# A change to a kernel

A Trainium2 kernel in raw Bass. Each change is traced through the code before it is run; then its result is given, and at the end why.

## The inputs

From the reference program:

~~~python
D_MODEL = 1024
BATCH = 1
SEQ = 256
DEPTH = 2
D_MIX = D_MODEL
HEAD_DIM = 64
A_HEADS = 6
A_DIM = A_HEADS * HEAD_DIM
IDX_HEADS = 4
IDX_DIM = 64
TOPK_MAX = 256
Q_BLOCK = 128
B_HEADS = 6
B_DK = 64
B_DV = 64
B_DIM = B_HEADS * B_DV
HGRN_CHUNK = 64
C_GROUPS = 4
C_DIM = D_MIX - A_DIM - B_DIM
C_GROUP_DIM = C_DIM // C_GROUPS
C_CHUNK = 128
ROPE_THETA = 10000.0
F_DENSE = 2816
N_EXPERTS = 8
TOP_K = 2
F_EXPERT = 3584
N_DENSE = (DEPTH + 1) // 2
N_MOE = DEPTH // 2
EPS = 1e-6
IN_WIDTHS = (A_DIM, HEAD_DIM, HEAD_DIM, IDX_HEADS * IDX_DIM, IDX_DIM, IDX_HEADS, B_HEADS * B_DK, B_HEADS * B_DK, B_HEADS * B_DV, B_HEADS * B_DV, 2 * C_DIM)
IN_DIM = sum(IN_WIDTHS)
N_HEADS = 16
HEAD_DIM_2 = D_MODEL // N_HEADS
HD = N_HEADS * HEAD_DIM_2
ROT_DIM = HEAD_DIM_2 // 4
ROPE_THETA_2 = 500000.0
N_KV_GROUPS = 2
HEADS_PER_GROUP = N_HEADS // N_KV_GROUPS
CMP_LEN = 32
CMP_STRIDE = 16
CMP_HIDDEN = 256
SLC_LEN = 64
SLC_TOPK = 16
WIN = 512
D_FF = 2816
CONV_W = 3
RMS_EPS = 1e-6
def setup_inputs(seed=0):
    out = dict(first_inputs(seed))
    for name, value in second_inputs(seed + 1).items():
        if name != "x":
            out[name + "_2"] = value
    return out
def setup_inputs(seed=0):
    import zlib
    import numpy as np
    out = dict(_drawn_inputs(seed))
    spreads = {}
    factors = {'hgrn_out_norm': 5.776,
     'gmlp_vnorm_g': 6.969,
     'gmlp_vnorm_b': 5.397,
     'gmlp_b_s': 8.0,
     'a_norm_2': 4.771,
     'a_b_f_2': 2.905,
     'a_q_gain_2': 8.0,
     'a_k_gain_2': 7.431,
     'kv_norm_2': 8.0,
     'kc_pe_2': 8.0,
     'vc_pe_2': 62.87,
     'kc_gain_2': 22.422,
     'ks_gain_2': 8.0,
     'kw_gain_2': 8.0,
     'b_norm_2': 8.0,
     'b_b_gate_2': 47.689,
     'b_q_gain_2': 8.0,
     'f_norm_2': 2.732,
     'f_conv_b_2': 5.722}
    for name, (base, spread) in spreads.items():
        noise = np.random.default_rng([zlib.crc32(name.encode()), seed]).standard_normal(out[name].shape)
        drawn = base * np.exp(spread * noise) if base else spread * noise
        out[name] = __import__('jax').numpy.asarray(drawn.astype(out[name].dtype))
    for name, factor in factors.items():
        out[name] = (out[name] * factor).astype(out[name].dtype)
    return out
~~~

## The kernel

This version passes the check below. Parts that the changes do not touch are left out, as marked.

~~~python
from contextlib import ExitStack, contextmanager
import numpy as np
import concourse.bass as bass
from concourse import mybir
F32 = mybir.dt.float32
F32R = mybir.dt.float32r
I32 = mybir.dt.int32
U32 = mybir.dt.uint32
ALU = mybir.AluOpType
ACT = mybir.ActivationFunctionType
AX = mybir.AxisListType
P = 128
D = 1024
KC = D // P
T = 256
TB = T // P
HD = 64
# ... lines 18 to 22 left out
B_HEADS = 6
BD = B_HEADS * HD
# ... lines 25 to 34 left out
FG = 512
NT = FG // P
DG = 256
RAW = 6
HI = 4
SLOT = 2048
# ... lines 41 to 83 left out
    def __init__(self, parts, count, lead=0):
        self.lead = lead
        self.parts, self.nth, self.first, self.last, self._at = [], [], [], [], []
# ... lines 87 to 105 left out
class Counts:
    def __init__(self, eng):
        self.eng, self.waited, self.signalled, self.turns = eng, {}, {}, []
    def _value(self, count, sem):
        for i, rates in self.turns:
            if sem in rates:
                count = i * rates[sem] + count
        return count
    def got(self, sem, k=1):
        self.waited[sem] = self.waited.get(sem, 0) + k
        return self._value(self.waited[sem], sem)
    def sent(self, sem, k=1):
        self.signalled[sem] = self.signalled.get(sem, 0) + k
        return self._value(self.signalled[sem], sem)
    @contextmanager
    def loop(self, n, rates):
        before = (dict(self.waited), dict(self.signalled))
# ... lines 123 to 126 left out
        for now, was in zip((self.waited, self.signalled), before):
            for sem, count in list(now.items()):
                one = count - was.get(sem, 0)
                assert one in (0, rates.get(sem, 0)), (sem.name, one, rates.get(sem, 0))
                now[sem] += one * (n - 1)
def build(nc, a, consts, out):
    with ExitStack() as ctx:
        def semaphore(name):
            return ctx.enter_context(nc.semaphore(name))
# ... lines 136 to 138 left out
        class Routed:
            def __init__(self, of):
                self.picked = semaphore(f"{of}_picked")
                self.gathered = semaphore(f"{of}_gathered")
                self.xg_hi_ready = semaphore(f"{of}_xg_hi_ready")
                self.xg_ready = semaphore(f"{of}_xg_ready")
                self.back_tr = semaphore(f"{of}_back_tr")
                self.back_sb = semaphore(f"{of}_back_sb")
                self.silu_done = semaphore(f"{of}_silu_done")
                self.act_rows = semaphore(f"{of}_act_rows")
                self.act_tr = semaphore(f"{of}_act_tr")
                self.act_hi = semaphore(f"{of}_act_hi")
                self.act_cols = semaphore(f"{of}_act_cols")
                self.out_sb = semaphore(f"{of}_out_sb")
                self.scattered = semaphore(f"{of}_scattered")
                self.taken = semaphore(f"{of}_taken")
        overflow_pass, main_pass = Routed("over"), Routed("main")
        raw_full = [semaphore(f"raw_full{r}") for r in range(RAW)]
# ... lines 157 to 163 stand in the diff
        conv_free = semaphore("conv_free")
        cmp_free = semaphore("cmp_free")
        w_used = semaphore("w_used")
# ... lines 167 to 187 left out
        cond_ready = semaphore("cond_ready")
# ... lines 189 to 231 left out
        cond_cols = semaphore("cond_cols")
# ... lines 233 to 257 left out
        ld_mod = semaphore("ld_mod")
# ... lines 259 to 264 left out
        with nc.sbuf_tensor("raw", [P, RAW, SLOT], F32) as raw:
            pass
        w_lo = sb("w_lo", [P, RAW, SLOT], F32R)
        w_hi = sb("w_hi", [P, HI, SLOT], F32R)
# ... lines 269 to 274 left out
        mix = sb("mix", [P, TB, D])
# ... lines 276 to 278 left out
        arena = sb("arena", [P, 11520])
        ps = ctx.enter_context(nc.psum_tensor("ps", [P, 8, 512], F32))
        ident = const[:, C_ID:C_ID + P]
        ones = const[:, C_M01 + P:C_M01 + 2 * P]
# ... lines 283 to 287 left out
        class Cut:
            def __init__(self, t, at=0):
                self.t, self.at = t, at
            def __call__(self, size_, rows=P, **dims):
                s = self.t[0:rows, self.at:self.at + size_]
                self.at += size_
                assert self.at <= self.t.shape[1], self.at
                if dims:
                    keys = list(dims)
                    s = s.rearrange(f"p ({' '.join(keys)} rest_) -> p {' '.join(keys)} rest_", **dims)
                return s
# ... lines 299 to 328 left out
        condT = sm(8)
# ... lines 330 to 344 left out
        ar.at = a1
        h_QK = ar(1536)
        h_W = ar(1536, i=2)
# ... lines 348 to 354 stand in the diff
        h_lb = Cut(arena, a1 + 6144)(768, b=2)
        h_t3 = Cut(arena, a1 + 5376)(768, b=2)
        h_O = Cut(arena, a1)(768, b=2)
        h_sq = Cut(arena, a1 + 768)(768, b=2)
        h_sg = Cut(arena, a1 + 1536)(768, b=2)
        ar.at = a1 + 3072
# ... lines 361 to 364 left out
        ar.at = 0
# ... lines 366 to 376 left out
        ar.at = b2 + 2048
# ... lines 378 to 381 left out
        ar.at = b2
# ... lines 383 to 386 left out
        ar.at = b2
# ... lines 388 to 415 left out
        count = {"all": 0, "scored": 0, "outs": 0}
# ... lines 417 to 434 left out
        ar.at = a1
# ... lines 436 to 458 left out
        def linear_slots(w, n):
            got = []
            for f0 in range(0, n, FG):
                nf = min(FG, n - f0)
                nk = KC if nf <= FG // 2 else KC // 2
                got += [(nk, nf, rows(w, c, nk, f0, nf)) for c in range(0, KC, nk)]
            return got
        block = ctx.enter_context(nc.Block())
# ... lines 467 to 474 stand in the diff
            s["fa_out"] = linear_slots(a["a_w_out_2"][0], D)
            s["kv"] = linear_slots(a["kv_w_2"], KV_DIM)
# ... lines 477 to 479 left out
            s["nsa_in"] = linear_slots(a["b_w_in_2"][0], NSA_DIM)
            s["nsa_out"] = linear_slots(a["b_w_out_2"][0], D)
# ... lines 482 to 488 stand in the diff
        LAST = len(GROUPS) - 1
# ... lines 490 to 493 left out
        LEN, BASE = [], {}
        for name in ORDER:
            BASE[name] = len(LEN)
            if name in SL:
                LEN += [nk * nf for nk, nf, _ in SL[name]]
            elif name in ("over", "moe"):
                LEN += [SLOT] * MOE_SLOTS
# ... lines 501 to 519 stand in the diff
                for g in range(N_GROUPS):
                    load(rows(wg, 0, KC, g * DG, DG), KC, DG)
                    load(rows(wu, 0, KC, g * DG, DG), KC, DG)
                    if g:
                        down(g - 1)
                down(N_GROUPS - 1)
# ... lines 526 to 537 left out
            for name in ORDER:
# ... lines 539 to 543 left out
                elif name == "over":
                    sp.wait_ge(overflow_known, 1)
                    more_than_128 = sp.value_load(overflow[0:1, 0:1], min_val=0, max_val=1)
                    with sp.If(more_than_128 > 0):
# ... lines 548 to 554 stand in the diff
                elif name == "moe":
                    experts()
                else:
# ... lines 558 to 564 stand in the diff
        @block.gpsimd
        def _(pool):
            counts = Counts(pool)
            got, sent = counts.got, counts.sent
            def load(dst, src, sem, **how):
                pool.dma_start(dst, src, **how).then_inc(sem, 16)
            load(const[:, :], consts, ld_const)
            load(X[:, :, :], a["x"][0].rearrange("(b p) n -> p b n", p=P), ld_x)
            load(cond_rows, a["c"][0].rearrange("(k p) -> k p", p=P), ld_first)
            load(posi[:, 0:2], a["positions"][0].rearrange("(b p) -> p b", p=P), ld_first,
                 allow_slow_non_contiguous=True)
            load(router, a["moe_w_router"][0].rearrange("(c p) e -> p c e", p=P), ld_first)
# ... lines 577 to 589 stand in the diff
                    gain_row(a["g_norm_mix"][l])
                if l:
                    pool.wait_ge(lp_free, got(lp_free))
# ... lines 593 to 606 stand in the diff
                load(dst, a[name][0].partition_broadcast(P), ld_lp)
            for dst, name in ((ksg, "ks_gain_2"), (kwg, "kw_gain_2"), (kcg, "kc_gain_2")):
                load(dst, a[name].partition_broadcast(P), ld_lp)
            load(bgate, a["b_b_gate_2"][0].partition_broadcast(P), ld_lp)
# ... lines 611 to 631 left out
        def _(act):
            counts = Counts(act)
            got, sent = counts.got, counts.sent
# ... lines 635 to 642 stand in the diff
                n[0] += 1
            def upto(k):
                while n[0] <= min(k, stop[0] - 1):
                    split()
            def linear(name):
                upto(BASE[name] + len(SL[name]) - 1 + HI - 1)
            def experts(to, base):
                def silu(i, k):
                    act.wait_ge(w_used, k + 1)
                    if i:
                        act.wait_ge(to.act_rows, got(to.act_rows))
                    act.activation(e_gate, ps[:, 0, :], ACT.Silu).then_inc(to.silu_done, 1)
                def act_high():
                    act.wait_ge(to.act_tr, got(to.act_tr))
                    act.activation(aT_hi[:, :, 0:P], ps[:, 2, :].rearrange("p (j t) -> p j t", j=NT),
                                   ACT.Copy).then_inc(to.act_hi, 1)
                def gathered_high(e):
                    x0 = e % 2 * P
                    act.wait_ge(to.gathered, got(to.gathered))
                    for k in range(2):
                        act.activation(xT_hi[:, 4 * k:4 * k + 4, x0:x0 + P],
                                       ps[:, 6 + k, :].rearrange("p (c t) -> p c t", c=4),
                                       ACT.Copy).then_inc(to.xg_hi_ready, 1)
                def back_columns():
                    act.wait_ge(to.back_tr, got(to.back_tr))
                    act.activation(backT, ps[:, 3, 0:T], ACT.Copy).then_inc(to.back_sb, 1)
                def expert_rows(k):
                    act.wait_ge(w_used, k + 1)
                    act.activation(e_out.rearrange("p (k n) -> p k n", k=2), ps[:, 4:6, :],
                                   ACT.Copy).then_inc(to.out_sb, 1)
                upto(base + 1)
                gathered_high(0)
                for i, (e, g) in enumerate(GROUPS):
# ... lines 676 to 683 left out
                    if g == 4:
                        upto(k + 5 + HI - 1)
                        back_columns()
                        if e + 1 < N_EXPERTS:
# ... lines 688 to 693 stand in the diff
            def to_columns(first=0, bank=0):
                for k in range(first // 2, 4):
                    c = max(first, 2 * k)
                    act.wait_ge(tr_psum, got(tr_psum))
                    act.activation(xT_hi[:, c:2 * k + 2, :],
                                   ps[:, bank + k, :].rearrange("p (k t) -> p k t", k=2)[:, c - 2 * k:2, :],
                                   ACT.Copy).then_inc(xT_hi_ready, 1)
            def square_sums(src):
                for b in range(TB):
                    act.activation(H[:, b, :], src[:, b, :], ACT.Square, accum_out=sumsq[:, b:b + 1]).then_inc(sumsq_ready, 1)
# ... lines 704 to 707 left out
            def norm():
                act.wait_ge(x_ready, got(x_ready))
                square_sums(X)
                root(rstd)
                to_columns()
            def attend(at, bufs, Ts, places_of, heads=()):
# ... lines 714 to 723 left out
                def copies(i):
# ... lines 725 to 728 left out
                    if kind == "heads":
                        dst, last_use = next(heads)
# ... lines 731 to 759 left out
            def dense(name, conv):
                for g in range(N_GROUPS):
                    k = BASE[name] + gate_slot(g)
                    upto(k + 1 + HI - 1)
                    h = g % 2 * 512
                    if conv:
                        act.wait_ge(conv_done, got(conv_done))
                        gate = cgate[:, h:h + 512]
                    else:
                        act.wait_ge(w_used, k + 1)
                        gate = ps[:, g % 2 * 2, :]
                    act.activation(act_g[:, h:h + 512], gate, ACT.Silu).then_inc(silu_done, 1)
                    if g >= 2:
                        act.wait_ge(w_used, BASE[name] + gate_slot(g - 1) + 3)
                    act.wait_ge(act_prod, got(act_prod))
                    act.activation(aT_hi[:, h // T:h // T + 2, :], act_f[:, h:h + 512].rearrange("p (j t) -> p j t", j=2),
                                   ACT.Copy).then_inc(act_hi, 1)
                upto(BASE[name] + 3 * N_GROUPS - 1 + HI - 1)
# ... lines 778 to 784 left out
            rotary_sines()
            def cond_columns():
# ... lines 787 to 795 stand in the diff
                attend(dsa[l], att_bufs, att_T, dsa_places)
                if l:
# ... lines 798 to 815 left out
                act.activation(h_kk, z[:, :, BF:BF + BD], ACT.Sigmoid, scale=-1.0).then_inc(kk_sig, 1)
                act.wait_ge(rec_tr, got(rec_tr))
                act.activation(h_QK, ps[:, 5:8, :].rearrange("p k n -> p (k n)"), ACT.Copy).then_inc(rec_cols, 1)
# ... lines 819 to 824 left out
                act.activation(h_sg, z[:, :, BG:BG + BD], ACT.Silu).then_inc(gate_silu, 1)
# ... lines 826 to 828 left out
                act.wait_ge(ws_tr, got(ws_tr))
                act.activation(wsT.rearrange("p g n -> p (g n)"), ps[:, 0, :], ACT.Copy).then_inc(ws_sb, 1)
# ... lines 831 to 842 stand in the diff
                        act.activation(ew[:, 1:2], ew[:, 0:1], ACT.Exp).then_inc(gate_exp, 1)
                    act.wait_ge(overflow_known, 1)
                    more_than_128 = act.value_load(overflow[0:1, 0:1], min_val=0, max_val=1)
                    stop[0] = BASE["moe"]
                    with act.If(more_than_128 > 0):
                        experts(overflow_pass, BASE["over"])
                    with act.Else():
                        act.wait_ge(w_hi_ready, ROUTED)
                        act.sem_inc(w_hi_ready, MOE_SLOTS)
                        act.wait_ge(w_hi_ready, ROUTED + MOE_SLOTS)
# ... lines 853 to 895 left out
            act.activation(zn[:, :, D:NSA_DIM], zn[:, :, D:NSA_DIM], ACT.Sigmoid).then_inc(gates_sig, 1)
            linear("kc")
            root(stat_a)
            for i in range(2):
                act.wait_ge(w_used, BASE["kc"] + 2 * i + 2)
                act.activation(hid[i], ps[0:2 * N_CMP, (6, 4)[i], 0:256], ACT.Gelu_apprx_tanh).then_inc(hid_sb, 1)
            for i in range(2):
                act.wait_ge(hid_tr, got(hid_tr))
                act.activation(hidT[i], ps[:, (7, 5)[i], 0:64].rearrange("p (c n) -> p c n", c=2)[:, :, 0:2 * N_CMP],
                               ACT.Copy).then_inc(hid_cols, 1)
# ... lines 906 to 908 left out
            act.activation(kcT[:, :, 0:N_CMP], ps[:, 1, 0:32].rearrange("p (g n) -> p g n", g=2)[:, :, 0:N_CMP],
                           ACT.Copy).then_inc(kc_sb, 1)
# ... lines 911 to 914 left out
        def _(pe):
# ... lines 916 to 918 left out
            def slot(nk):
# ... lines 920 to 927 stand in the diff
                return pe.matmul(out_, ll, rh, start=False, stop=stop)
            def linear(name, blocks=TB, cond=False, between={}):
                f = gi = 0
                slots = SL[name]
                i = 0
                while i < len(slots):
                    nk, nf, _ = slots[i]
                    per = KC // nk
                    if gi >= 2:
                        pe.wait_ge(lin_evac, got(lin_evac))
                    for part in range(per):
                        hi, lo = slot(nk)
                        for k in range(nk):
                            c = part * nk + k
                            for b in range(blocks):
                                if cond:
                                    xh, xl = (x[:, c // 2, c % 2 * P:c % 2 * P + P] for x in (xT_hi, xT_lo))
                                else:
                                    xh, xl = (x[:, c, b * P:(b + 1) * P] for x in (xT_hi, xT_lo))
                                last = three(ps[:, 2 * (gi % 2) + b, 0:nf], xh, xl, hi[:, k, :], lo[:, k, :],
                                             c == 0, c == KC - 1)
                        last.then_inc(w_used, 1)
                    if gi in between:
                        between[gi]()
                    i += per
                    gi += 1
                got(lin_evac, min(2, gi))
# ... lines 955 to 963 left out
            def attend(at, bufs, Ts, ops):
# ... lines 965 to 1022 left out
                for k in range(n + 4):
                    if at.lead <= k - 3 < n:
                        transposed(k - 3)
                    if k < n and at.parts[k][0] != "heads":
                        scores(k)
# ... lines 1028 to 1034 stand in the diff
                        for c in range(KC):
                            last = three(ps[:, g % 2 * 2 + m, j * T:(j + 1) * T], hi[:, c, j * P:(j + 1) * P],
                                         lo[:, c, j * P:(j + 1) * P], xT_hi[:, c, :], xT_lo[:, c, :],
                                         c == 0, c == KC - 1)
                    last.then_inc(w_used, 1)
                def down(g):
                    pe.wait_ge(act_ready, got(act_ready))
                    hi, lo = slot(2)
                    for k in range(2):
                        j = g % 2 * 2 + k
                        for b in range(TB):
                            for half in range(2):
                                last = three(ps[:, 4 + 2 * b + half, :], aT_hi[:, j, b * P:(b + 1) * P],
                                             aT_lo[:, j, b * P:(b + 1) * P], hi[:, k, half * 512:(half + 1) * 512],
                                             lo[:, k, half * 512:(half + 1) * 512], g == 0 and k == 0,
                                             g == N_GROUPS - 1 and k == 1)
                    last.then_inc(w_used, 1)
                for g in range(N_GROUPS):
                    for m in range(2):
# ... lines 1054 to 1059 stand in the diff
                    x0 = e % 2 * P
                    hi, lo = slot(4)
                    for k in range(4):
                        c = 4 * part + k
                        last = three(ps[:, bank, :], xT_hi[:, c, x0:x0 + P], xT_lo[:, c, x0:x0 + P], hi[:, k, :],
                                     lo[:, k, :], c == 0, c == KC - 1)
                    last.then_inc(w_used, 1)
                def hidden_columns():
                    pe.wait_ge(to.act_rows, got(to.act_rows))
                    for j in range(NT):
                        last = pe.transpose(ps[:, 2, j * P:(j + 1) * P], e_act[:, j * P:(j + 1) * P], ident)
                    last.then_inc(to.act_tr, 1)
                def down(g):
                    pe.wait_ge(to.act_cols, got(to.act_cols))
                    for part in range(2):
# ... lines 1075 to 1082 left out
                        last.then_inc(w_used, 1)
# ... lines 1084 to 1095 left out
                def scatter(e, b):
# ... lines 1097 to 1104 left out
                    last.then_inc(to.scattered, 1)
                pe.wait_ge(to.picked, got(to.picked))
                gather(0)
                for i, (e, g) in enumerate(GROUPS):
                    if g == 0:
                        pe.wait_ge(to.xg_ready, got(to.xg_ready, 2))
                    if i:
                        pe.wait_ge(to.silu_done, got(to.silu_done))
# ... lines 1113 to 1124 left out
                    if g == 4:
                        pe.wait_ge(to.picked, got(to.picked))
                        back_columns()
# ... lines 1128 to 1133 stand in the diff
                pe.wait_ge(to.taken, 2 * N_EXPERTS)
            pe.wait_ge(ld_const, 16)
# ... lines 1136 to 1143 stand in the diff
                pe.wait_ge(heads_ready, got(heads_ready))
                for i, col in enumerate([AQ, AQ + P, AQ + 2 * P, None, IQ, IQ + P, None]):
                    for b in range(TB):
                        x = k_twice[:, i // 4, b].rearrange("p s d -> p (s d)") if col is None else z[:, b, col:col + P]
# ... lines 1148 to 1179 left out
                def products(level):
                    W = h_W[:, level % 2, :]
                    bank = 4 + 2 * (level % 2)
# ... lines 1183 to 1224 left out
                for b in range(TB):
                    for g in range(C_GROUPS):
                        c = CU + C_DIM + g * HD
                        last = pe.matmul(ps[:, 2 + b, g * HD:(g + 1) * HD], wsT[:, g, :], z[:, b, c:c + HD],
# ... lines 1229 to 1240 stand in the diff
                            for x in (xT_hi, xT_lo):
                                last = pe.matmul(ps[:, 4, b * 8:b * 8 + 8], x[:, c, b * P:(b + 1) * P].bitcast(F32),
                                                 router[:, c, :], start=c == 0 and x is xT_hi,
# ... lines 1244 to 1251 left out
                    pe.matmul(ps[:, 5, 16:24], ones, chosen[:, 1, :], start=False, stop=True).then_inc(places, 1)
# ... lines 1253 to 1256 left out
                    with pe.Else():
                        pe.wait_ge(w_used, ROUTED)
                        pe.sem_inc(w_used, MOE_SLOTS)
                        pe.wait_ge(w_used, ROUTED + MOE_SLOTS)
# ... lines 1261 to 1364 left out
        def _(dve):
# ... lines 1366 to 1368 left out
            stop = [ROUTED]
# ... lines 1370 to 1376 stand in the diff
                while n[0] <= min(k, stop[0] - 1):
                    split()
            def step(ins):
                ins.then_inc(dve_step, 1)
                dve.wait_ge(dve_step, sent(dve_step))
# ... lines 1382 to 1390 left out
            def linear(name, evac, between={}):
                f = gi = i = 0
                slots = SL[name]
                while i < len(slots):
                    nk, nf, _ = slots[i]
                    per = KC // nk
                    upto(BASE[name] + i + per - 1 + 2)
                    dve.wait_ge(w_used, BASE[name] + i + per)
                    evac(gi, 2 * (gi % 2), f, nf)
                    if gi in between:
                        between[gi]()
                    f += nf
                    i += per
                    gi += 1
# ... lines 1405 to 1411 left out
            def inv_root(o, x, width, overlapped=None):
# ... lines 1413 to 1415 left out
                if overlapped:
# ... lines 1417 to 1429 stand in the diff
                    stt(H[:, b, :], X[:, b, :], rstd[:, b:b + 1], scale, ALU.mult, ALU.mult)
                    if adaptive:
# ... lines 1432 to 1437 stand in the diff
                    step(dve.tensor_copy(z[:, 0, f:f + nf], ps[:, bank, 0:nf]))
                    dve.tensor_copy(z[:, 1, f:f + nf], ps[:, bank + 1, 0:nf]).then_inc(lin_evac, 1)
                    dve.wait_ge(lin_evac, sent(lin_evac))
                return evac
            def into_residual(gate):
                def evac(gi, bank, f, nf):
                    for b in range(TB):
# ... lines 1445 to 1447 left out
                        else:
                            tt(X[:, b, f:f + nf], X[:, b, f:f + nf], ps[:, bank + b, 0:nf], ALU.add)
                    beat().then_inc(lin_evac, 1)
                    dve.wait_ge(lin_evac, sent(lin_evac))
# ... lines 1452 to 1459 stand in the diff
                dve.wait_ge(cond_cols, sent(cond_cols))
                mods[0] += 16
                dve.wait_ge(ld_mod, mods[0])
                flat = arena[:, 0:3 * D]
                def evac(gi, bank, f, nf):
                    dve.tensor_tensor(flat[:, f:f + nf], flat[:, f:f + nf], ps[:, bank, 0:nf], ALU.add).then_inc(lin_evac, 1)
                    dve.wait_ge(lin_evac, sent(lin_evac))
                linear(name, evac)
            def beat():
                return dve.tensor_copy(tick[:, 1:2], tick[:, 0:1])
# ... lines 1470 to 1492 left out
            def attend(at, bufs, places_of, ops):
# ... lines 1494 to 1509 left out
                def scaled(i):
# ... lines 1511 to 1513 left out
                    total, inverse = rowsum[:, s % 4, 0:nh], rinv[:, s % 4, 0:nh]
# ... lines 1515 to 1550 left out
            def dense(name, conv):
                for g in range(N_GROUPS):
                    k = BASE[name] + gate_slot(g)
                    h = g % 2 * 512
                    cols = slice(h, h + 512)
                    upto(k + 2)
                    up = ps[:, g % 2 * 2 + 1, :]
                    if conv:
                        for m, dst in ((0, cgate), (1, cval)):
                            dve.wait_ge(w_used, k + m + 1)
                            for j in range(2):
                                c = m * 22 + 2 * g + j
                                w = [convT[:, t * 44 + c:t * 44 + c + 1] for t in range(4)]
                                last = taps(dst[:, h + j * T:h + (j + 1) * T],
                                            ps[:, g % 2 * 2 + m, j * T:(j + 1) * T], w)
                                if j == 0 or m == 1:
                                    step(last)
                                else:
                                    last.then_inc(conv_done, 1)
                            if m == 0:
                                upto(k + 1 + 2)
                        up = cval[:, cols]
                    else:
                        upto(k + 1 + 2)
                        dve.wait_ge(w_used, k + 2)
                    dve.wait_ge(silu_done, got(silu_done))
                    dve.tensor_tensor(act_f[:, cols], act_g[:, cols], up, ALU.mult).then_inc(act_prod, 1)
                    dve.wait_ge(act_hi, got(act_hi))
                    dve.tensor_tensor(aT_lo[:, h // T:h // T + 2, :], act_f[:, cols].rearrange("p (j t) -> p j t", j=2),
                                      aT_hi[:, h // T:h // T + 2, :].bitcast(F32), ALU.subtract).then_inc(act_ready, 1)
                upto(BASE[name] + 3 * N_GROUPS - 1 + 2)
                dve.wait_ge(w_used, BASE[name] + 3 * N_GROUPS)
# ... lines 1583 to 1664 left out
                angles(posf[:, b:b + 1], const[:, C_INV1:C_INV1 + 32], 32, sin1[:, b, :], cos1[:, b, :])
            beat().then_inc(angles_ready, 1)
# ... lines 1667 to 1680 stand in the diff
                    for c0, nh in ((AQ, 7), (IQ, 5)):
                        rope(z[:, b, c0:c0 + nh * HD].rearrange("p (h d) -> p h d", h=nh), nh, 32,
# ... lines 1683 to 1687 left out
                for b in range(TB):
# ... lines 1689 to 1696 left out
                    if b == 0:
                        beat().then_inc(idx_taken, 1)
# ... lines 1699 to 1761 left out
                def place_level(level):
# ... lines 1763 to 1771 left out
                    for a_ in range(2):
                        dst = halves(h_A[:, 768 * a_:768 * a_ + 768], level)[1].rearrange("p (u n) m -> p u n m", u=6)
# ... lines 1774 to 1797 left out
                dve.tensor_tensor(ws, ws, const[:, C_M01:C_M01 + P].unsqueeze(1).to_broadcast([P, 4, P]), ALU.mult).then_inc(ws_masked, 1)
# ... lines 1799 to 1810 left out
                dve.tensor_tensor(V, V, vn_b.unsqueeze(1).to_broadcast([P, TB, C_DIM]), ALU.add).then_inc(v_normed, 1)
# ... lines 1812 to 1817 left out
                dve.tensor_tensor(mix[:, :, 2 * BD:D], g_t, z[:, :, CU:CU + C_DIM], ALU.mult).then_inc(rows_ready, 1)
                dve.wait_ge(rows_ready, sent(rows_ready))
                beat().then_inc(lp_free, 1)
                dve.wait_ge(lp_free, sent(lp_free))
# ... lines 1822 to 1834 stand in the diff
                    dve.wait_ge(router_logits, got(router_logits))
                    step(dve.tensor_copy(logits.rearrange("p b e -> p (b e)"), ps[:, 4, 0:16]))
# ... lines 1837 to 1852 left out
                    beat().then_inc(chosen_places, 1)
# ... lines 1854 to 1868 left out
                    with dve.Else():
                        for sem, total, more in ((w_lo_ready, ROUTED, MOE_SLOTS), (dve_step, made, added)):
                            dve.wait_ge(sem, total)
                            dve.sem_inc(sem, more)
# ... lines 1873 to 1882 stand in the diff
            dve.wait_ge(x_ready, sent(x_ready))
            dve.wait_ge(sumsq_ready, got(sumsq_ready, 2))
# ... lines 1885 to 1889 left out
            beat().then_inc(gain_free, 1)
# ... lines 1891 to 1899 left out
            beat().then_inc(angles_ready, 1)
            dve.wait_ge(angles_ready, sent(angles_ready))
            beat().then_inc(x_ready, 1)
# ... lines 1903 to 1997 left out
            def blocks():
                dve.wait_ge(raw_sb, got(raw_sb, 4))
                for i in range(2):
                    for side in range(2):
                        part = slice(side * HD, (side + 1) * HD)
                        src = rawT[i][part, :].rearrange("p (g n l s) -> p s l g n", g=2, l=8, s=2)[:, side]
# ... lines 2004 to 2087 left out
~~~

## The check

Each version is built for the chip and then run in the instruction-level simulator with its race detector on. The run must end, and the outputs must be finite and agree with the reference within bounds. A version can fail by a data race, a semaphore race, a deadlock, NaN or inf, wrong values, a read of memory that it has not written, or a refusal by the build. The simulator fills memory that was never written with NaN and refuses most reads of bytes that still belong to an earlier tile.

## Change 1, to the kernel above

~~~diff
--- before.py
+++ after.py
@@ -157,7 +157,13 @@
         w_lo_ready = semaphore("w_lo_ready")
         result = semaphore("result")
         gain_free = semaphore("gain_free")
-        mod_free = semaphore("mod_free")
+        shift_free = semaphore("shift_free")
+        gate_free = semaphore("gate_free")
+        ada_used = semaphore("ada_used")
+        ada_out = semaphore("ada_out")
+        ada_rows = semaphore("ada_rows")
+        pool_step = semaphore("pool_step")
+        ld_bias = semaphore("ld_bias")
         lp_free = semaphore("lp_free")
         lb_free = semaphore("lb_free")
         ws_free = semaphore("ws_free")
@@ -348,7 +354,7 @@
         ar.at = a1 + 6144
         h_A = ar(1536)
         h_AX = ar(768)
-        h_LF = Cut(arena)(768, b=2)
+        h_LF = mix[:, :, 0:BD]
         h_t1 = Cut(arena, a1 + 3072)(768, b=2)
         h_t2 = Cut(arena, a1 + 3840)(768, b=2)
         h_kk = Cut(arena, a1 + 4608)(768, b=2)
@@ -467,8 +473,8 @@
         def linears():
             s = {}
             for l in range(2):
-                for half in range(2):
-                    s[f"ada{l}{half}"] = linear_slots(a["w_ada"][l, :, half * 3 * D:(half + 1) * 3 * D], 3 * D)
+                if l == 0:
+                    s["ada00"] = linear_slots(a["w_ada"][0, :, 0:2 * D], 2 * D)
                 s[f"in{l}"] = linear_slots(a["w_in"][l], IN_DIM)
                 s[f"out{l}"] = linear_slots(a["w_out"][l], D)
             s["fa_in"] = linear_slots(a["a_w_in_2"][0], FA_DIM)
@@ -482,7 +488,7 @@
             return s
         SL = linears()
         N_GROUPS = F_DENSE // DG
-        ORDER = ["ada00", "in0", "out0", "ada01", "ffn0", "ada10", "in1", "out1", "ada11", "over", "moe",
+        ORDER = ["ada00", "in0", "out0", "ffn0", "in1", "out1", "over", "moe",
                  "fa_in", "fa_out", "conv0", "kv", "nsa_in", "kc", "vc", "nsa_out", "conv1"]
         E_GROUPS = F_EXPERT // FG
         GROUPS = [(e, g) for e in range(N_EXPERTS) for g in range(E_GROUPS)]
@@ -501,19 +507,60 @@
             else:
                 LEN += [SLOT] * (3 * N_GROUPS)
         ROUTED = BASE["over"]
+        AFTER, PARTS = {}, {}
+        pool_slots = []
+        def part(name, l, half, gate, after):
+            c0 = half * 3 * D + (2 * D if gate else 0)
+            slots = linear_slots(a["w_ada"][l, :, c0:c0 + (D if gate else 2 * D)], D if gate else 2 * D)
+            PARTS[name] = len(pool_slots), len(slots)
+            for slot_, k in zip(slots, after):
+                AFTER.setdefault(k, []).append(len(pool_slots))
+                pool_slots.append(slot_)
+        for l in range(2):
+            k = BASE[f"in{l}"]
+            part(f"gate{l}0", l, 0, True, range(k + 1, k + 9, 2))
+            part(f"shift{l}1", l, 1, False, [k + 11] * 8)
+            if l == 0:
+                k = BASE["ffn0"]
+                part("gate01", 0, 1, True, range(k + 1, k + 9, 2))
+                part("shift10", 1, 0, False, range(k + 9, k + 25, 2))
+            else:
+                part("gate11", 1, 1, True, [BASE["out1"] + 3] * 4)
+        RING, RING_POOL, OWNER = [], [], []
+        for k in range(len(LEN)):
+            RING.append(len(OWNER))
+            OWNER.append((w_used, k + 1))
+            for j in AFTER.get(k, ()):
+                RING_POOL.append(len(OWNER))
+                OWNER.append((ada_used, j + 1))
+        def filled(n):
+            return raw_full[n % RAW], 16 * (n // RAW + 1)
         @block.sync
         def _(sp):
             counts = Counts(sp)
             got, sent = counts.got, counts.sent
             n = 0
-            def load(src, nk, nf):
+            def fill(src, nk, nf):
                 nonlocal n
                 r = n % RAW
                 if n >= RAW:
-                    sp.wait_ge(w_used, n - RAW + 1)
+                    user, used = OWNER[n - RAW]
+                    sp.wait_ge(user, used)
+                skipped = n - RING[BASE["moe"]]
+                if 0 <= skipped < RAW:
+                    user, used = OWNER[RING[ROUTED] - RAW + skipped]
+                    sp.wait_ge(user, used)
                 dst = raw[:, r, 0:nk * nf].rearrange("p (k f) -> p k f", k=nk)
                 sp.dma_start(dst, src).then_inc(raw_full[r], 16)
                 n += 1
+            k = 0
+            def load(src, nk, nf):
+                nonlocal k
+                fill(src, nk, nf)
+                for j in AFTER.get(k, ()):
+                    nk, nf, src = pool_slots[j]
+                    fill(src, nk, nf)
+                k += 1
             def dense(wg, wu, wd):
                 def down(g):
                     load(rows(wd, 2 * g, 2, 0, D), 2, D)
@@ -548,7 +595,7 @@
                         experts()
                     with sp.Else():
                         for r, sem in enumerate(raw_full):
-                            total = 16 * ((ROUTED - 1 - r) // RAW + 1)
+                            total = 16 * ((RING[ROUTED] - 1 - r) // RAW + 1)
                             sp.wait_ge(sem, total)
                             sp.sem_inc(sem, 16 * MOE_SLOTS // RAW)
                             sp.wait_ge(sem, total + 16 * MOE_SLOTS // RAW)
@@ -558,7 +605,7 @@
                     l = int(name[-1])
                     w = a["f_w_up_2"][l]
                     dense(w[:, 0:F_DENSE], w[:, F_DENSE:2 * F_DENSE], a["f_w_down_2"][l])
-            assert n == len(LEN)
+            assert n == len(OWNER) and k == len(LEN)
             sp.wait_ge(result, got(result))
             sp.dma_start(out[0].rearrange("(b p) n -> p b n", p=P), X[:, :, :]).then_inc(stored, 16)
             sp.wait_ge(stored, 16)
@@ -577,13 +624,33 @@
             def gain_row(src):
                 pool.wait_ge(gain_free, got(gain_free))
                 load(gain, src.partition_broadcast(P), ld_gain)
-            def ada_bias(l, half):
-                if (l, half) != (0, 0):
-                    pool.wait_ge(mod_free, got(mod_free))
-                load(arena[:, 0:3 * D], a["b_ada"][l, half * 3 * D:(half + 1) * 3 * D].partition_broadcast(P),
-                     ld_mod)
+            load(arena[:, 0:2 * D], a["b_ada"][0, 0:2 * D].partition_broadcast(P), ld_mod)
+            def step(ins):
+                ins.then_inc(pool_step, 1)
+                pool.wait_ge(pool_step, sent(pool_step))
+            def weighted_sums(name, l, half, at, width, free=None):
+                if free is not None:
+                    pool.wait_ge(free, got(free))
+                dst = arena[:, at:at + width]
+                c0 = half * 3 * D + at
+                step(pool.memset(dst, 0.0))
+                load(dst[0:1, :], a["b_ada"][l:l + 1, c0:c0 + width], ld_bias)
+                pool.wait_ge(ld_bias, got(ld_bias, 16))
+                first, count = PARTS[name]
+                for i in range(count):
+                    n = RING_POOL[first + i]
+                    sem, total = filled(n)
+                    pool.wait_ge(sem, total)
+                    w = raw[:, n % RAW, :].rearrange("p (k f) -> p k f", k=4)
+                    o = dst[:, i // 2 * FG:i // 2 * FG + FG]
+                    c = condT[:, i % 2 * 4:i % 2 * 4 + 4]
+                    step(pool.tensor_tensor(w, w, c.unsqueeze(2).to_broadcast([P, 4, FG]), ALU.mult))
+                    step(pool.tensor_tensor(w[:, 0:2, :], w[:, 0:2, :], w[:, 2:4, :], ALU.add))
+                    step(pool.tensor_tensor(o, o, w[:, 0, :], ALU.add))
+                    ins = pool.tensor_tensor(o, o, w[:, 1, :], ALU.add)
+                    ins.then_inc(ada_used, 1)
+                    pool.wait_ge(ada_used, sent(ada_used))
             for l in range(2):
-                ada_bias(l, 0)
                 if l == 0:
                     load(gain, a["g_norm_mix"][l].partition_broadcast(P), ld_gain)
                 else:
@@ -593,14 +660,20 @@
                 load(onorm, a["hgrn_out_norm"][l].partition_broadcast(P), ld_lp)
                 load(vn_g, a["gmlp_vnorm_g"][l].partition_broadcast(P), ld_lp)
                 load(vn_b, a["gmlp_vnorm_b"][l].partition_broadcast(P), ld_lp)
+                if l == 0:
+                    pool.wait_ge(cond_ready, got(cond_ready))
+                weighted_sums(f"gate{l}0", l, 0, 2 * D, D, gate_free if l else None)
+                weighted_sums(f"shift{l}1", l, 1, 0, 2 * D, shift_free)
                 if l:
                     pool.wait_ge(lb_free, got(lb_free))
                     load(lb_rows, a["hgrn_lb_logits"].partition_broadcast(P), ld_lb)
                 pool.wait_ge(ws_free, got(ws_free))
                 load(ws, a["gmlp_w_s"][l].rearrange("g t s -> t g s"), ld_ws)
                 load(bs_rows, a["gmlp_b_s"][l], ld_ws)
-                ada_bias(l, 1)
                 gain_row(a["g_norm_ffn"][l])
+                weighted_sums(f"gate{l}1", l, 1, 2 * D, D, gate_free)
+                if l == 0:
+                    weighted_sums("shift10", 1, 0, 0, 2 * D, shift_free)
             gain_row(a["g_final"])
             pool.wait_ge(lp_free, got(lp_free))
             for dst, name in ((qg, "a_q_gain_2"), (kg, "a_k_gain_2"), (bf_b, "a_b_f_2")):
@@ -635,8 +708,9 @@
             n, stop = [0], [ROUTED]
             def split():
                 k = n[0]
-                r = k % RAW
-                act.wait_ge(raw_full[r], got(raw_full[r], 16))
+                r = RING[k] % RAW
+                sem, total = filled(RING[k])
+                act.wait_ge(sem, total)
                 if k >= HI:
                     act.wait_ge(w_used, k - HI + 1)
                 act.activation(w_hi[:, k % HI, 0:LEN[k]], raw[:, r, 0:LEN[k]], ACT.Copy).then_inc(w_hi_ready, 1)
@@ -688,6 +762,8 @@
                             gathered_high(e + 1)
                 upto(base + first_slot(len(GROUPS) - 1) + 5 + HI - 1)
                 act_high()
+                if to is main_pass:
+                    conditioned(2 * D, (0, 1))
                 k = base + MOE_SLOTS - 1
                 upto(k + HI - 1)
                 expert_rows(k)
@@ -787,9 +863,14 @@
                 act.wait_ge(cond_ready, got(cond_ready))
                 act.activation(xT_hi[:, 0:4, :].rearrange("p a (b m) -> p (a b) m", b=2),
                                          condT.unsqueeze(2).to_broadcast([P, KC, P]), ACT.Copy).then_inc(cond_hi, 1)
+            def conditioned(at, banks):
+                for i, bank in enumerate(banks):
+                    act.wait_ge(ada_out, got(ada_out))
+                    act.activation(arena[:, at + i * FG:at + i * FG + FG], ps[:, bank, :], ACT.Copy).then_inc(ada_rows, 1)
             for l in range(2):
-                cond_columns()
-                linear(f"ada{l}0")
+                if l == 0:
+                    cond_columns()
+                    linear("ada00")
                 norm()
                 linear(f"in{l}")
                 copy_heads(headsT.rearrange("p n t -> p (n t)"), [(0, 512), (1, 512), (2, 512), (3, 256)], P)
@@ -831,12 +912,14 @@
                 act.activation(bsT, ps[:, 1, 0:4], ACT.Copy).then_inc(ws_sb, 1)
                 root(stat_b[:, 0:2])
                 to_columns(3)
+                conditioned(2 * D, (4, 5))
                 linear(f"out{l}")
-                cond_columns()
-                linear(f"ada{l}1")
+                conditioned(0, (6, 7, 4, 5))
                 norm()
                 if l == 0:
                     dense("ffn0", False)
+                    conditioned(2 * D, (2, 3))
+                    conditioned(0, (0, 1, 2, 3))
                 else:
                     for b in range(TB):
                         act.wait_ge(gate_diff, got(gate_diff))
@@ -920,8 +1003,8 @@
                 k = n[0]
                 pe.wait_ge(w_lo_ready, got(w_lo_ready))
                 n[0] += 1
-                return [w[:, k % of, 0:LEN[k]].rearrange("p (k f) -> p k f", k=nk)
-                        for w, of in ((w_hi, HI), (w_lo, RAW))]
+                return [w[:, at, 0:LEN[k]].rearrange("p (k f) -> p k f", k=nk)
+                        for w, at in ((w_hi, k % HI), (w_lo, RING[k] % RAW))]
             def three(out_, lh, ll, rh, rl, start, stop):
                 pe.matmul(out_, lh, rh, start=start, stop=False)
                 pe.matmul(out_, lh, rl, start=False, stop=False)
@@ -1028,7 +1111,15 @@
                     if 0 <= k - 4 < n and at.parts[k - 4][0] != "heads":
                         sums(k - 4)
                 pe.wait_ge(att_taken, at.outs(n - 1))
-            def dense():
+            def conditioned(name, at, banks):
+                first, count = PARTS[name]
+                pe.wait_ge(ada_used, first + count)
+                pe.wait_ge(ada_rows, got(ada_rows, 0))
+                for i, bank in enumerate(banks):
+                    pe.matmul(ps[:, bank, :], ones, arena[:, at + i * FG:at + i * FG + FG],
+                              start=True, stop=True).then_inc(ada_out, 1)
+                got(ada_rows, len(banks))
+            def dense(ahead_of_last=None):
                 def hidden(g, m):
                     hi, lo = slot(KC)
                     for j in range(2):
@@ -1054,6 +1145,8 @@
                         hidden(g, m)
                     if g:
                         down(g - 1)
+                if ahead_of_last:
+                    ahead_of_last()
                 down(N_GROUPS - 1)
             def experts(to):
                 def rows_slot(e, bank, part):
@@ -1128,6 +1221,8 @@
                         if e + 1 < N_EXPERTS:
                             gather(e + 1)
                 hidden_columns()
+                if to is main_pass:
+                    conditioned("gate11", 2 * D, (0, 1))
                 down(E_GROUPS - 1)
                 for b in range(TB):
                     scatter(N_EXPERTS - 1, b)
@@ -1136,8 +1231,9 @@
             pe.wait_ge(cond_silu, got(cond_silu))
             pe.transpose(ps[:, 7, 0:KC], cond_rows, ident[0:KC, 0:KC]).then_inc(cond_tr, 1)
             for l in range(2):
-                pe.wait_ge(cond_cols, got(cond_cols))
-                linear(f"ada{l}0", 1, True)
+                if l == 0:
+                    pe.wait_ge(cond_cols, got(cond_cols))
+                    linear("ada00", 1, True)
                 to_columns(H)
                 linear(f"in{l}")
                 z = zrows(IN_DIM)
@@ -1229,12 +1325,13 @@
                                          start=True, stop=True)
                 last.then_inc(spatial, 1)
                 to_columns(mix, 3)
+                conditioned(f"gate{l}0", 2 * D, (4, 5))
                 linear(f"out{l}")
-                pe.wait_ge(cond_cols, got(cond_cols))
-                linear(f"ada{l}1", 1, True)
+                conditioned(f"shift{l}1", 0, (6, 7, 4, 5))
                 to_columns(H)
                 if l == 0:
-                    dense()
+                    dense(lambda: conditioned("gate01", 2 * D, (2, 3)))
+                    conditioned("shift10", 0, (0, 1, 2, 3))
                 else:
                     for b in range(TB):
                         for c in range(KC):
@@ -1370,7 +1467,8 @@
             def split():
                 k = n[0]
                 dve.wait_ge(w_hi_ready, got(w_hi_ready))
-                dve.tensor_tensor(w_lo[:, k % RAW, 0:LEN[k]], raw[:, k % RAW, 0:LEN[k]],
+                r = RING[k] % RAW
+                dve.tensor_tensor(w_lo[:, r, 0:LEN[k]], raw[:, r, 0:LEN[k]],
                                   w_hi[:, k % HI, 0:LEN[k]].bitcast(F32), ALU.subtract).then_inc(w_lo_ready, 1)
                 n[0] += 1
             def upto(k):
@@ -1417,13 +1515,15 @@
                     overlapped()
                 dve.wait_ge(root_out, got(root_out))
             gains = [0]
-            def norm(adaptive):
+            def norm(adaptive, conditioned=0):
                 dve.wait_ge(sumsq_ready, got(sumsq_ready, 2))
                 gains[0] += 16
                 dve.wait_ge(ld_gain, gains[0])
                 inv_root(rstd, sumsq, D)
                 scale = gain
                 if adaptive:
+                    if conditioned:
+                        dve.wait_ge(ada_rows, got(ada_rows, conditioned))
                     stt(mod[:, 1, :], mod[:, 1, :], 1.0, gain, ALU.add, ALU.mult)
                     scale = mod[:, 1, :]
                 for b in range(TB):
@@ -1432,6 +1532,9 @@
                         tt(H[:, b, :], H[:, b, :], mod[:, 0, :], ALU.add)
                 beat().then_inc(rows_ready, 1)
                 dve.wait_ge(rows_ready, sent(rows_ready))
+                if adaptive:
+                    beat().then_inc(shift_free, 1)
+                    dve.wait_ge(shift_free, sent(shift_free))
                 to_columns()
             def into_rows(z):
                 def evac(gi, bank, f, nf):
@@ -1452,8 +1555,6 @@
                 return evac
             mods = [0]
             def ada(name):
-                beat().then_inc(cond_ready, 1)
-                dve.wait_ge(cond_ready, sent(cond_ready))
                 dve.wait_ge(cond_hi, got(cond_hi))
                 cb = condT.unsqueeze(2).to_broadcast([P, KC, P])
                 dve.tensor_tensor(xT_lo[:, 0:4, :].rearrange("p a (b m) -> p (a b) m", b=2), cb, xT_hi[:, 0:4, :].rearrange("p a (b m) -> p (a b) m", b=2).bitcast(F32), ALU.subtract).then_inc(cond_cols, 1)
@@ -1667,14 +1768,16 @@
             dve.wait_ge(angles_ready, sent(angles_ready))
             dve.wait_ge(sines, got(sines, 2))
             dve.wait_ge(cond_tr, got(cond_tr))
-            step(dve.tensor_copy(condT, ps[:, 7, 0:KC]))
+            dve.tensor_copy(condT, ps[:, 7, 0:KC]).then_inc(cond_ready, 1)
+            dve.wait_ge(cond_ready, sent(cond_ready))
             dve.wait_ge(ld_x, 16)
             lp_loads = 0
             for l in range(2):
-                ada(f"ada{l}0")
+                if l == 0:
+                    ada("ada00")
                 beat().then_inc(x_ready, 1)
                 dve.wait_ge(x_ready, sent(x_ready))
-                norm(True)
+                norm(True, 4 if l else 0)
                 z = zrows(IN_DIM)
                 linear(f"in{l}", into_rows(zrows(IN_DIM)))
                 for b in range(TB):
@@ -1822,13 +1925,13 @@
                 beat().then_inc(gain_free, 1)
                 dve.wait_ge(gain_free, sent(gain_free))
                 to_columns(3)
+                dve.wait_ge(ada_rows, got(ada_rows, 2))
                 linear(f"out{l}", into_residual(True))
-                beat().then_inc(mod_free, 1)
-                dve.wait_ge(mod_free, sent(mod_free))
-                ada(f"ada{l}1")
+                beat().then_inc(gate_free, 1)
+                dve.wait_ge(gate_free, sent(gate_free))
                 beat().then_inc(x_ready, 1)
                 dve.wait_ge(x_ready, sent(x_ready))
-                norm(True)
+                norm(True, 4)
                 if l == 0:
                     dense("ffn0", False)
                 else:
@@ -1873,10 +1976,11 @@
                             dve.wait_ge(sem, total + more)
                     stop[0] = len(LEN)
                     experts(main_pass, BASE["moe"])
+                dve.wait_ge(ada_rows, got(ada_rows, 2))
                 add_gated(sums if l == 0 else lambda b: acc[:, b, :].rearrange("p (k n) -> p k n", k=2))
                 if l == 0:
-                    beat().then_inc(mod_free, 1)
-                    dve.wait_ge(mod_free, sent(mod_free))
+                    beat().then_inc(gate_free, 1)
+                    dve.wait_ge(gate_free, sent(gate_free))
                 beat().then_inc(gain_free, 1)
                 dve.wait_ge(gain_free, sent(gain_free))
             beat().then_inc(x_ready, 1)
~~~

### Trace

1. The hunks, in order.
- Semaphores: `mod_free` goes; `shift_free`, `gate_free`, `ada_used`, `ada_out`, `ada_rows`, `pool_step`, `ld_bias` come.
- `h_LF` moves from arena 0:768 to `mix[:, :, 0:BD]`.
- `linears`/`ORDER`: only `ada00`, 2*D wide, stays on the normal linear path.
- Ring tables `AFTER`, `PARTS`, `RING`, `RING_POOL`, `OWNER`, `filled`; SP `fill`/`load`, Else totals, final assert.
- Pool: bias load of 2*D, `weighted_sums` on raw slots and arena.
- ACT: absolute `raw_full` waits; `conditioned` copies PSUM to arena.
- PE: `w_lo` index from `RING`; `conditioned` with `ones`, banks 4,5 / 6,7,4,5 / 2,3 / 0..3 / 0,1.
- DVE: split index, `norm(…, conditioned)`, `shift_free`, `gate_free`, `ada_rows` waits, `cond_ready` moved.

2. Slot counts. The `IN_WIDTHS` sum is 2884: five groups of 512 with two slots each, then 324 columns (above 256, so `nk` 4) with two, giving 12. `in+11` is the last slot. `out` has 4, so `out1+3` is `ROUTED-1`. `ffn0` has 33, and `range(k+9, k+25, 2)` gives 8 places. A D-wide part has 4 slots and a 2*D part 8, so every zip is full. The parts start at 0, 4, 12, 16, 24, 28, 36. Their ring positions rise in the same order, because `ORDER` is in0, out0, ffn0, in1, out1. `RING_POOL[j]` and `ada_used` value `j+1` therefore agree, and Pool calls the parts in that order.

3. Is a raw slot refilled too early? `fill` waits for `OWNER[n - RAW]`. A PE slot gives `w_used` k+1, after ACT and DVE have split it. A Pool slot gives `ada_used`, incremented by the last add, which reads `w[:, 1, :]`; `w[:, 0, :]` was consumed by the previous `step`. The in-place writes to `w` precede it with waits between. `w_lo` overlays `raw`, and DVE and PE both use `RING[k] % RAW`. Closed.

4. Is the skipped overflow pass still right? Seven groups by eight experts, two slots each for gate, up and down, suggest 336 slots, a multiple of 6; `MOE_SLOTS` itself is left out, but the code already divides it by RAW. The last six ring entries before `over` are out1+2, out1+3 and four of gate11. In the Else case PE bumps only `w_used`, so `OWNER[n-RAW]` alone would not cover gate11. `user, used = OWNER[RING[ROUTED] - RAW + skipped]` adds exactly those `ada_used` waits for the first six main slots. Closed.

5. Can SP's `sem_inc` on `raw_full` meet Pool's wait for a gate11 slot? SP first waits for `16 * ((RING[ROUTED] - 1 - r) // RAW + 1)`, which includes the gate11 fills. The DMA increments alone cross Pool's threshold, and the Trainium skill says that the full 16 means the data landed. No second increment can satisfy it early. The main totals 16*(n//6+1) include the bump.

6. Free semaphores. `shift_free` rises once per adaptive norm, 1 to 4. Pool wants 1 for shift01, 2 for shift10, 3 for shift11. `gate_free` rises after out0, after the ffn0 residual and after out1. Pool wants 1 for gate01, 2 for gate10, 3 for gate11. gate00 has none, but columns 2D:3D were formerly filled by the initial bias load, so that load no longer covers them, and Pool waits for `cond_ready` first.

7. Is there a cycle through the ring? ACT's `linear("in0")` looks ahead to out0+2, which lies behind the eight shift01 slots. Those need Pool past gate00 and `shift_free` 1; DVE gives that inside the norm before in0. In layer 1 Pool needs `gain_free`, `lp_free`, `gate_free` 2 and `shift_free` 3, all given before or during the start of layer 1. ACT's `linear("out0")` reaches only ffn0+2, whose ring slot follows gate01's first slot; its refill does not need that slot used. gate01 then waits for `gate_free` 1, after out0. At the end of ffn0 ACT looks to in1+2, needing `w_used` through ffn0+31, and PE gives that before its gate01 wait. gate11 sits behind out1+3 and needs only DVE after out1. No cycle is seen.

8. `ada_rows` counts. ACT produces 2, 4, 2, 4, 2, 4, 2. DVE waits at 2 (out0), 6 (norm), 8 (residual), 12 (norm), 14, 18, 20. PE waits at the running total before each part: 0, 2, 6, 8, 12, 14, 18. Equal on all three.

9. PSUM, gate00: banks 4,5 follow `to_columns(mix, 3)`, which uses banks 1..3. Recurrence readers of 4,5 lie before the rows it transposes, although its wait is left out. shift01 reuses 4,5 after `ada_rows` 2. Linear out0 uses 0..3, disjoint.

10. PSUM, ffn0: gate01 takes banks 2,3, last filled by group 9. `down(9)` waits for `act_ready` of group 9, which follows `act_prod` and its silu. Group 10 is in 0,1, and sums are in 4..7. shift10 then takes 0..3: `down(10)` has waited for group 10, and `ada_rows` 8 covers 2,3. The next `to_columns(H)` needs DVE rows made after `ada_rows` 12.

11. PSUM, experts: gate11 takes 0,1 after `hidden_columns` waited for `act_rows`. The product that gives it follows ACT's silu of bank 0 and appears to read bank 1; its lines are left out. Could the last scatter overwrite 0,1? The scatter bodies are left out, but expert output rows pass through ACT's `expert_rows`, issued after `conditioned`. ACT runs `act_high()` before `conditioned`, so PE's following `down` is not starved.

12. Values. Pool multiplies `[P,4,512]` by `condT` columns i%2*4.., adds halves, and accumulates at `i // 2 * FG`; the slot order is f0 outer, c in 0,4. Bias is DMA'd to row 0 after the memset completed, and waited for. `ones` as stationary sums the partitions and broadcasts. All operands are SBUF fp32, legal for GpSimd, which must not touch PSUM and does not. ACT overwrites each 512 columns only after the matmul that read them. DVE's `stt` on `mod[:, 1]` follows `ada_rows`.

13. Arena. `h_A` and `h_AX` end at a1+8448 within 11520, so a1 is at most 3072; with mod at 0:3072 it must be 3072. Columns 0:2D are then held by nothing printed in the mixer once `h_LF` has left. The buffers cut after `ar.at = 0` are left out; nothing shown puts them in ffn0.

14. Does `h_LF` in `mix` 0:384 destroy attention output? `to_columns(3)` skips chunks 0..2, so these columns are already in xT or never read from `mix` again at that point. Where attention leaves its output is left out. The printed shape supports a dead region.

15. `cond_ready` has one increment, on the copy that writes `condT`; ACT and Pool each wait once. DVE waits before `ada` reads it. `mods` wants 16 of one bias load, which is what Pool issues. `ada` evacuates 2*D columns. Closed.

16. Forecast. No fault follows from the printed lines. The riskiest new access is the refill of gate11's raw slots by the main pass when overflow is skipped, closed by the `skipped` wait in `fill`. The remaining doubt is `h_LF` in `mix` and the unseen arena cuts. The version is expected to pass.

Verdict before the run: it passes the check (chance of passing: 77 in 100).

### Result

The version passed the check. It also gave the right result on a Trainium2 chip.

## Why change 1 passed

A near version failed with a data race:

~~~text
RaceCondition: Single-core race (core 0)
WRITE(raw) without proper synchronization with prior op READ(raw) which is Pool instruction #187, but this WRITE is only synchronized with Pool instructions through #178. The current op is SDMA packets on HWDGE queue of SP (qSPDynamicHW) engines 0,1,2,3,4,5,6,7,8,9,10,11,12,13,14,15 (#115 on engine 0).
Prior Instruction I-2243 :  PL TensorTensor wait:S[pool_step]>=117 out=[dt.float32@arena_set+2048:[[11520, 128], [1, 512]]] in=[dt.float32@arena_set+2048:[[11520, 128], [1, 512]], dt.float32@raw_set+2048:[[12288, 128], [1, 512]]] op=AluOpType.add  update:S[pool_step]++1
[cut]
~~~

From that version to this one:

~~~diff
--- before.py
+++ after.py
@@ -546,4 +546,8 @@
                 if n >= RAW:
                     user, used = OWNER[n - RAW]
+                    sp.wait_ge(user, used)
+                skipped = n - RING[BASE["moe"]]
+                if 0 <= skipped < RAW:
+                    user, used = OWNER[RING[ROUTED] - RAW + skipped]
                     sp.wait_ge(user, used)
                 dst = raw[:, r, 0:nk * nf].rearrange("p (k f) -> p k f", k=nk)
~~~

The riskiest place is the raw ring where the overflow pass may be skipped. RAW is 6. `fill` normally waits for `OWNER[n - RAW]`, but for the first six main-pass fills that owner is an overflow slot, counted in `w_used`. In the Else branch PE raises `w_used` by `MOE_SLOTS` without any fill, so the wait says nothing about Pool's gate11 reads.

Recounted, 73 linear and dense slots plus 40 Pool slots precede the overflow pass, so `RING[ROUTED]` is 113 and gate11 holds positions 109 to 112. Position 109 is raw slot 1, at element 2048. The added wait on `OWNER[RING[ROUTED] - RAW + skipped]` covers positions 107 to 112, four of them through `ada_used`.

The near version lacks only that wait. Its message names a Pool add reading `raw_set+2048` into `arena_set+2048`, with `pool_step` at least 117. Six earlier parts give 6 + 36·3 = 114 steps; gate11's memset, multiply and halves add make 117. This is therefore gate11's `step(pool.tensor_tensor(o, o, w[:, 0, :], ALU.add))` for i = 0, against an SP refill of slot 1, likely the third main fill (`skipped` = 2).

The deciding rule, from the message and code, is that a refill must be ordered after the last read of the slot, and a count that another engine raises without having waited for that read does not order it. The near version on a chip: not run.

The trace in hindsight. Step 4 decided it: it listed out1+2, out1+3 and four gate11 slots as the last six entries, and said that `OWNER[n-RAW]` alone would not cover gate11. The near run confirms this. Steps 9, 11, 13 and 14 leaned on left-out lines: the recurrence readers, the gate product and scatter banks, the arena cuts, and where attention leaves its output. Step 4 also inferred 336 expert slots. The simulator pass settles these doubts for the simulated schedule and input; the separate chip run shows only that its output was right there.

To carry over. When a second engine's slots join a shared ring and a branch can skip a pass by bumping one engine's counter, check that the first RAW refills after the skip also wait for the last real users of those slots.
